# A change to a kernel

A Trainium2 kernel in Tile for eight cores. Each change is traced through the code before it is run; then its result is given, and at the end why.

## The inputs

From the reference program:

~~~python
D_MODEL = 1024
BATCH = 1
SEQ = 512
DEPTH = 1
N_HEADS = 16
HEAD_DIM = 64
N_KV = 4
HPG = N_HEADS // N_KV
ATTN_DIM = N_HEADS * HEAD_DIM
KV_DIM = N_KV * HEAD_DIM
CMP_BLOCK = 32
CMP_STRIDE = 16
CMP_HIDDEN = 256
SEL_BLOCK = 64
N_SEL = 16
WINDOW = 512
Q_BLOCK = 128
FORCE_BONUS = 1e4
LRU_WIDTH = 1024
LRU_BLOCKS = 16
LRU_BW = LRU_WIDTH // LRU_BLOCKS
CONV_W = 4
LRU_C = 8.0
D_FF = -(-8 * D_MODEL // 768) * 256
IN_DIM = ATTN_DIM + 6 * KV_DIM + 3 * N_HEADS + 2 * LRU_WIDTH + 2 * D_MODEL
EPS = 1e-6
kernel_name = "hybrid_nsa_rglru_gated_block"
~~~

The reference program's inputs, by name, type and shape, before any split over the cores:

~~~text
x: bfloat16 [1, 512, 1024]
norm1_g: bfloat16 [1, 1024]
w_in: bfloat16 [1, 1024, 6704]
q_norm_g: bfloat16 [1, 64]
k_norm_g: bfloat16 [1, 3, 64]
cmp_pos_k: bfloat16 [1, 32, 64]
cmp_w1_k: bfloat16 [1, 32, 64, 256]
cmp_b1_k: bfloat16 [1, 256]
cmp_w2_k: bfloat16 [1, 256, 64]
cmp_b2_k: bfloat16 [1, 64]
cmp_pos_v: bfloat16 [1, 32, 64]
cmp_w1_v: bfloat16 [1, 32, 64, 256]
cmp_b1_v: bfloat16 [1, 256]
cmp_w2_v: bfloat16 [1, 256, 64]
cmp_b2_v: bfloat16 [1, 64]
conv_w: bfloat16 [1, 4, 1, 1024]
conv_b: bfloat16 [1, 1024]
lru_wa: bfloat16 [1, 16, 64, 64]
lru_ba: bfloat16 [1, 1024]
lru_wi: bfloat16 [1, 16, 64, 64]
lru_bi: bfloat16 [1, 1024]
lru_lambda: bfloat16 [1, 1024]
w_o_attn: bfloat16 [1, 1024, 1024]
w_o_lru: bfloat16 [1, 1024, 1024]
w_out: bfloat16 [1, 1024, 1024]
norm2_g: bfloat16 [1, 1024]
w_gate: bfloat16 [1, 1024, 2816]
w_up: bfloat16 [1, 1024, 2816]
w_down: bfloat16 [1, 2816, 1024]
~~~

## The kernel

This version passes the check below. Parts that the changes do not touch are left out, as marked.

~~~python
import numpy as np
import ml_dtypes
import concourse.bass as bass
from concourse import mybir
C8 = ("core_a", "core_b", "hbm")
A = mybir.ActivationFunctionType
ALU = mybir.AluOpType
BF = mybir.dt.bfloat16
F16 = mybir.dt.float16
F32 = mybir.dt.float32
EPS = 1e-6
NH = 2
TH = 512 // NH
QT = TH // 128
# ... lines 15 to 31 left out
def _tables():
    p = np.arange(128)
    ident = np.eye(128, dtype=np.float32)
    bones = np.zeros((128, 128), np.float32)
    bones[:64, :64] = 1.0 / 64
    bones[64:, 64:] = 1.0 / 64
    cend = np.arange(31) * 16 + 31
    cb = np.concatenate([ident, bones], 1).astype(ml_dtypes.bfloat16)
    kk = np.arange(-384, 128)
    krel = np.where(kk[None, :] <= p[:, None], kk[None, :], -1e32).astype(np.float32)
    tq = np.arange(4)[None, :, None] * 128 + p[:, None, None]
    crel = np.where(cend[None, None, :] <= tq, cend[None, None, :], -1e32).astype(np.float32)
    tt = np.zeros((128, 32), np.float32)
    tt[:31, :31] = np.eye(31)
    tt[31, :31] = 1.0
    cf = np.concatenate([krel, crel.reshape(128, 124), tt], 1).astype(np.float32)
    sl = np.power(2.0, -8.0 * np.arange(1, 17) / 16).astype(np.float32)
    per = np.zeros((8, 128, 2), np.float32)
    for c in range(8):
        per[c] = -sl[2 * c:2 * c + 2]
# ... lines 52 to 69 stand in the diff
        self.cc = cc
        self.sems = list(cc.sems)
    def __call__(self, ev, src, pattern, how="repeat"):
        s = self.sems.pop(0)
        n = self.cc.remote_dma_broadcast_einops(ev, src, remote_sem=s, **{how: pattern})
        self.cc.wait_inc(s, n, acquire=[ev])
def kernel(tc, ins, outs):
    nc = tc.nc
    cb_np, cf_np, per_np = _tables()
    cb_d = nc.inline_tensor(cb_np, name="tab_cb")
    cf_d = nc.inline_tensor(cf_np, name="tab_cf")
    per_d = nc.inline_tensor(per_np, name="tab_per")
    V, S, P, T, D = nc.vector, nc.scalar, nc.gpsimd, nc.tensor, nc.sync
    with tc.sbuf_pool(name="w", bufs=1) as wp, tc.sbuf_pool(name="t", bufs=2) as tp, \
            tc.psum_pool(name="ps", bufs=1) as pp:
        def W(shape, dt, name):
            return wp.tile(shape, dt, name=name)
        ev_l = W([128, 8, 512], BF, "ev_l")
        ev = {"l": ev_l}
        for h in range(NH):
            ev["a", h] = W([128, 8, TH], BF, f"ev_a{h}")
            ev["m", h] = W([128, 8, TH], BF, f"ev_m{h}")
            ev["x", h] = W([128, 8, TH], BF, f"ev_x{h}")
            ev["s", h] = W([128, 8, QT], F32, f"ev_s{h}")
            for f in range(3):
                ev["g", h, f] = W([128, 8, TH], BF, f"ev_g{h}{f}")
            for u in range(QT):
                ev["o", h, u] = W([128, 8, 128], BF, f"ev_o{h}{u}")
        with tc.collective(replica_groups=[list(range(8))], shared_outs=[e[:] for e in ev.values()],
                           sems=len(ev)) as cc:
            _body(tc, ins, outs, W, tp, pp, ev, _Exchange(cc), cb_d, cf_d, per_d)
def _body(tc, ins, outs, W, tp, pp, ev, xchg, cb_d, cf_d, per_d):
    nc = tc.nc
    V, S, P, T, D = nc.vector, nc.scalar, nc.gpsimd, nc.tensor, nc.sync
    def tmp(shape, dt, name, bufs=2, tag=None):
        return tp.tile(shape, dt, name=name, tag=tag or name, bufs=bufs)
    def k1(shape, dt, name):
        return tmp(shape, dt, name, 10, "k1")
    def big(shape, dt, name):
        return tmp(shape, dt, name, 3, "big")
    def wt(name):
        return tmp([128, 8, 128], BF, name, 7, "wt")
    def mm(shape=(128, 512), dt=F32):
        return pp.tile(list(shape), dt, name="mm", tag="mm", bufs=6)
    def after(inst, other):
        tc.add_manual_dep(inst.ins, other.ins.name, mybir.DependencyInfo(
            mybir.DependencyClass.Sync, mybir.DependencyReason.DATA), reason="group activation tables")
    pid = D.partition_id()
    grp = pid // 2
    def small(name, shape, src, dt=BF):
        t = W(shape, dt, name)
        D.dma_start(out=t[:], in_=src)
        return t
    def col1(src):
        return src.rearrange("(p o) -> p o", o=1)
    def wcols(name, c0):
        t = wt(name)
        D.dma_start(out=t[:], in_=win[:, :, bass.ds(pid * 128 + c0, 128)])
        return t
    def kvpair(t, j0, j1):
        for a, j in enumerate((j0, j1)):
            D.dma_start(out=t[:, :, 64 * a:64 * a + 64], in_=win[:, :, bass.ds(grp * 64 + 1024 + 256 * j, 64)])
    def wload(t, src):
        D.dma_start(out=t[:], in_=src)
        return t
    win = ins["w_in"][0].rearrange("(k p) n -> p k n", p=128)
    x_sb = big([128, 4, 1024], BF, "x_sb")
    xin = ins["x"][0].rearrange("(i p) d -> p i d", p=128)
    D.dma_start(out=x_sb[:, 0], in_=xin[:, 0])
    cb = W([128, 256], BF, "cb")
    D.dma_start(out=cb[:], in_=cb_d[:])
    ident, bones = cb[:, 0:128], cb[:, 128:256]
    for i in range(1, 4):
        D.dma_start(out=x_sb[:, i], in_=xin[:, i])
    g1 = small("g1", [128, 8], ins["norm1_g"][0].rearrange("(k p) -> p k", p=128))
    wq = wcols("wq", 0)
    gq = W([128, 1], BF, "gq")
    for h in range(2):
        D.dma_start(out=gq[64 * h:64 * h + 64], in_=col1(ins["q_norm_g"][0]))
    gk = small("gk", [128, 1], ins["k_norm_g"][0, 1:3].rearrange("a (p o) -> (a p) o", o=1))
    wkk = wt("wkk")
    kvpair(wkk, 2, 4)
    lam = small("lam", [128, 1], col1(ins["lru_lambda"][0]))
    wl = wcols("wl", 2608)
    cw = small("cw", [128, 4], ins["conv_w"][0, :, 0, :].rearrange("i p -> p i"))
    cbias = small("cbias", [128, 1], col1(ins["conv_b"][0]))
    wkc = wt("wkc")
    kvpair(wkc, 0, 1)
    pos = {}
    for n in "kv":
        pos[n] = small("pos" + n, [16, 128], ins["cmp_pos_" + n][0].rearrange("(j l) d -> j (l d)", l=2))
    war = small("war", [128, 64], ins["lru_wa"][0].rearrange("b k j -> (b k) j"))
    wir = small("wir", [128, 64], ins["lru_wi"][0].rearrange("b k j -> (b k) j"))
    ba = small("ba", [128, 1], col1(ins["lru_ba"][0]))
    bi = small("bi", [128, 1], col1(ins["lru_bi"][0]))
    per = small("per", [128, 2], per_d[bass.ds(pid, 1)].rearrange("a p n -> (a p) n"), F32)
    cf = small("cf", [128, 668], cf_d[:], F32)
    krel, crel, tt = cf[:, 0:512], cf[:, 512:636], cf[:, 636:668]
    wg_l = wcols("wg_l", 3632)
    wv = W([128, 8, 134], BF, "wv")
    kvpair(wv, 3, 5)
    D.dma_start(out=wv[:, :, 128:134], in_=win[:, :, bass.ds(pid * 6 + 2560, 6)])
    w1, w2, b1 = {}, {}, {}
    for n in "kv":
        w1[n] = big([128, 16, 256], BF, "w1" + n)
        D.dma_start(out=w1[n][:], in_=ins["cmp_w1_" + n][0].rearrange("(j l) d f -> (l d) j f", l=2))
        b1[n] = small("b1" + n, [128, 2], ins["cmp_b1_" + n][0].rearrange("(h p) -> p h", p=128))
    for n in "kv":
        w2[n] = W([128, 2, 128], BF, "w2" + n)
        for h in range(2 if n == "k" else 1):
            D.dma_start(out=w2[n][:, :, 64 * h:64 * h + 64],
                        in_=ins["cmp_w2_" + n][0].rearrange("(h p) d -> p h d", p=128))
    wm = [wcols("wm0", 4656)]
    wm.append(wcols("wm1", 5680))
    wol = wload(wt("wol"), ins["w_o_lru"][0].rearrange("(k p) n -> p k n", p=128))
    gc = W([128, 1], BF, "gc")
    b2k = W([128, 1], BF, "b2k")
    for h in range(2):
        r = slice(64 * h, 64 * h + 64)
        D.dma_start(out=gc[r], in_=col1(ins["k_norm_g"][0, 0]))
        D.dma_start(out=b2k[r], in_=col1(ins["cmp_b2_k"][0]))
    b2v = small("b2v", [1, 64], ins["cmp_b2_v"][:, :])
    woa = wload(wt("woa"), ins["w_o_attn"][0].rearrange("(k p) n -> p k n", p=128))
    xo = small("xo", [128, 4, 128], xin[:, :, bass.ds(pid * 128, 128)])
    g2 = small("g2", [128, 1], col1(ins["norm2_g"][0]))
    wout = wload(wt("wout"), ins["w_out"][0].rearrange("(k p) n -> p k n", p=128))
    wga = wload(big([128, 8, 352], BF, "wga"), ins["w_gate"][0].rearrange("(k p) n -> p k n", p=128))
    wup = wload(big([128, 8, 352], BF, "wup"), ins["w_up"][0].rearrange("(k p) n -> p k n", p=128))
    wdn = big([128, 8, 3, 128], BF, "wdn")
    wds = ins["w_down"][0].rearrange("(r q) n -> q r n", q=352)
    for f, (f0, fn) in enumerate(((0, 128), (128, 128), (256, 96))):
        D.dma_start(out=wdn[0:fn, :, f], in_=wds[f0:f0 + fn])
    hT = W([128, 8, 512], F16, "hT")
    wai = W([128, 2, 128], BF, "wai")
    P.memset(wai[:], 0.0)
    epst = W([128, 1], F32, "epst")
    V.memset(epst[:], EPS)
    mhalf = W([128, QT], F32, "mhalf")
    V.memset(mhalf[:], -0.5)
    ones = W([128, 128], BF, "ones")
    V.memset(ones[:], 1.0)
    onesf = W([128, 128], F32, "onesf")
    P.memset(onesf[:], 1.0)
    zw = W([128, 512], BF, "zw")
    V.memset(zw[:], 0.0)
    pw = mm()
    for _ in range(14):
        T.matmul(pw[:], zw[:, 0:128], zw[:], start=True, stop=True)
    S.preload_act_table_set("natural_log_exp_and_others")
    ssa = W([128, 4], F32, "ssa")
    ssb = W([128, 4], F32, "ssb")
# ... lines 221 to 256 stand in the diff
            last = T.matmul(p[:], w[:, k], hT[:, k], start=k == 0, stop=k == 7)
        return p
    gqs = W([128, 1], F32, "gqs")
    P.tensor_scalar(gqs[:], gq[:], -0.125, None, op0=ALU.mult)
    sp = W([128, 6], F32, "sp")
    P.tensor_scalar(sp[:, 0:1], lam[:], -1.0, 0.0, op0=ALU.mult, op1=ALU.max)
    cbf = W([128, 1], F32, "cbf")
    P.tensor_copy(cbf[:], cbias[:])
    hb = W([128, 2], F32, "hb")
    P.tensor_scalar(hb[:, 0:1], ba[:], 0.5, None, op0=ALU.mult)
    P.tensor_scalar(hb[:, 1:2], bi[:], 0.5, None, op0=ALU.mult)
    for a, raw in enumerate((war, wir)):
        for b in range(2):
            r = slice(64 * b, 64 * b + 64)
            P.tensor_copy(wai[r, a, r], raw[r])
    dgc = k1([128, 4, 128], BF, "dgc")
    for i in range(4):
        P.tensor_scalar(dgc[:, i], ident, cw[:, i:i + 1], None, op0=ALU.mult)
    S.activation(sp[:, 1:2], lam[:], A.Abs)
    S.activation(sp[:, 1:2], sp[:, 1:2], A.Exp, scale=-1.0)
    S.activation(sp[:, 1:2], sp[:, 1:2], A.Ln, bias=1.0)
    P.tensor_tensor(sp[:, 2:3], sp[:, 0:1], sp[:, 1:2], op=ALU.add)
    P.tensor_scalar(sp[:, 3:4], sp[:, 2:3], 4.0, None, op0=ALU.mult)
    P.tensor_scalar(sp[:, 4:5], sp[:, 2:3], -4.0, None, op0=ALU.mult)
    xbp = W([128, 516], BF, "xbp")
    P.memset(xbp[:, 0:4], 0.0)
    kb2 = [W([128, 512], F32, "kb2"), krel]
    cb2 = W([128, 2, 4, 31], F32, "cb2")
    for h in range(2):
# ... lines 286 to 292 stand in the diff
        sq = tmp([128, 512], BF, "sq", 3)
        S.activation(sq[:, :n], p[:, :n], A.Square)
        return sq
    def hn_mean(sq, n=512):
        pm = mm()
        T.matmul(pm[:, :n], bones, sq[:, :n], start=True, stop=True)
        return pm
    def hn_rsqrt(pm, n=512):
        rr = tmp([128, 512], F32, "rr")
        S.activation(rr[:, :n], pm[:, :n], A.Ln, bias=epst[:])
        S.activation(rr[:, :n], rr[:, :n], A.Exp, scale=-0.5)
        return rr
    def hn_scale(p, rr, gain, out, n=512):
        V.scalar_tensor_tensor(out, p[:, :n], gain, rr[:, :n], op0=ALU.mult, op1=ALU.mult)
    vt = W([128, 4, 128], BF, "vt")
    gts = W([128, 4, 6], F32, "gts")
    def values(i2):
        pv = mm([128, 2, 134])
        for i in range(2):
            for k in range(8):
                ti = 2 * i2 + i
                T.matmul(pv[:, i], hT[:, k, 128 * ti:128 * ti + 128], wv[:, k], start=k == 0, stop=k == 7)
        return pv
    def values_out(i2, pv):
        V.tensor_copy(vt[:, 2 * i2:2 * i2 + 2], pv[:, :, 0:128])
        V.tensor_scalar(gts[:, 2 * i2:2 * i2 + 2], pv[:, :, 128:134], -80.0, None, op0=ALU.max)
    hx = W([128, 2, 2, 31], F32, "hx")
    hu = W([128, 2, 2, 31], F32, "hu")
    hid = W([128, 2, 2, 31], BF, "hid")
    kb = [W([128, 16, 32], BF, "kb" + n) for n in "kv"]
    b1f = [W([128, 2], F32, "b1f" + n) for n in "kv"]
    def blocks(pc, a, l, eng):
        src = pc[64 * a:64 * a + 64]
        dst = kb[a][64 * l:64 * l + 64, :, 0:31].rearrange("p j n -> p n j")
        eng(dst[:, :, 0:8], src[:, 0:496].rearrange("p (n j l) -> p l n j", j=8, l=2)[:, l])
        eng(dst[:, :, 8:16], src[:, 16:512].rearrange("p (n j l) -> p l n j", j=8, l=2)[:, l])
    def positions():
        pq = mm([128, 2, 16], BF)
        for a, n in enumerate("kv"):
            T.transpose(pq[:, a], pos[n][:], ident[0:16, 0:16])
        return pq
    def positions_out(pq):
# ... lines 335 to 356 stand in the diff
        V.tensor_tensor(hu[:], hu[:], hx[:], op=ALU.mult)
        V.tensor_scalar(hu[:], hu[:], -27.0, None, op0=ALU.max)
    def gelu_act():
        S.activation(hu[:], hu[:], A.Exp, scale=-1.5957691216057308)
        S.activation(hu[:], hu[:], A.Ln, bias=1.0)
        S.activation(hu[:], hu[:], A.Exp, scale=-1.0)
    def gelu_out():
        V.tensor_tensor(hid[:], hx[:], hu[:], op=ALU.mult)
    kcb = W([128, 32], F32, "kcb")
    kcT = W([128, 32], F16, "kcT")
    vc = W([32, 64], BF, "vc")
    def compressed_k():
        pkc = mm([128, 32])
        for f in range(2):
            T.matmul(pkc[:, 0:31], w2["k"][:, f], hid[:, 0, f], start=f == 0, stop=f == 1)
        return pkc
    def compressed_v():
        pvc = mm([32, 64])
        for f in range(2):
            T.matmul(pvc[0:31], hid[:, 1, f], w2["v"][:, f, 0:64], start=f == 0, stop=False)
        T.matmul(pvc[0:31], ones[0:1, 0:31], b2v[:], start=False, stop=True)
        return pvc
    po = [pp.tile([128, TH], F32, name=f"po{h}", tag=f"po{h}", bufs=1) for h in range(NH)]
    attT = [W([128, TH], BF, f"attT{h}") for h in range(NH)]
    class Item:
        def __init__(self, i, h):
            self.i, self.h, self.n = i, h, 128 * (i + 1)
            self.hf, u = divmod(i, QT)
            self.hr = slice(64 * h, 64 * h + 64)
            self.us = slice(128 * u, 128 * u + 128)
        def scores(self):
            i, n = self.i, self.n
            self.pS = [mm() for _ in range(2)]
            for b in range(2):
                T.matmul(self.pS[b][:, 0:n], qT[self.hr, 128 * i:128 * i + 128], kT[b][self.h][self.hr, 0:n],
                         start=True, stop=True)
        def rowmax(self):
            n = self.n
            self.nm = tmp([128, 2], F32, "nm", 9)
            self.sb = [tmp([128, 512], F32, "sb", 6) for _ in range(2)]
            for b in range(2):
                V.tensor_tensor_reduce(out=self.sb[b][:, 0:n], in0=self.pS[b][:, 0:n], in1=kb2[self.h][:, 512 - n:512],
                                       scale=1.0, scalar=3e38, op0=ALU.add, op1=ALU.min,
# ... lines 400 to 448 left out
    def cmp_rowmax(pscs):
        for h in range(2):
            V.tensor_tensor(sbc[:, h], pscs[h][:, :, 0:31], cb2[:, h], op=ALU.add)
        V.tensor_reduce(nmc[:], sbc[:], axis=mybir.AxisListType.X, op=ALU.min)
        V.tensor_scalar(nmc[:], nmc[:], 1e20, None, op0=ALU.min)
        V.tensor_tensor(sbc[:], sbc[:], wide(nmc), op=ALU.subtract)
    def cmp_exp():
        S.activation(sbc[:], sbc[:], A.Exp, scale=-1.0)
    def cmp_weights():
        V.tensor_reduce(smc[:], sbc[:], axis=mybir.AxisListType.X, op=ALU.add)
        V.tensor_scalar(smc[:], smc[:], 1e-30, None, op0=ALU.max)
        V.reciprocal(smc[:], smc[:])
        for h in range(2):
            V.tensor_tensor(smc[:, h], smc[:, h], gts[:, :, 3 * h:3 * h + 1].rearrange("p i o -> p (i o)"),
                            op=ALU.mult)
        V.tensor_tensor(pbc[:], sbc[:], wide(smc), op=ALU.mult)
    def cmp_trans():
        pct = mm([32, 2, 512], BF)
        for h in range(2):
            for i in range(4):
                T.transpose(pct[0:31, h, 128 * i:128 * i + 128], pbc[:, h, i], ident)
        return pct
    def att_end(hf):
        for h in range(2):
            hr = slice(64 * h, 64 * h + 64)
            T.matmul(po[hf][hr], vc[0:31], ptc[0:31, h, hf * TH:hf * TH + TH], start=False, stop=True)
    def att_out(hf):
        V.tensor_copy(attT[hf][:], po[hf][:])
        xchg(ev["a", hf][:], attT[hf][:], "R p f -> S p R f")
    it = [Item(i, h) for i in range(4) for h in range(2)]
    qT = W([128, 512], F16, "qT")
    kk = W([128, 512], F16, "kk")
    ksw = W([128, 512], F16, "ksw")
    kT = [[kk, ksw], [ksw, kk]]
    xc = W([128, 512], BF, "xc")
    gg = W([128, 512], BF, "gg")
    th = [W([128, 512], F32, f"th{a}") for a in range(2)]
    z = W([128, 512], F32, "z")
    av = W([128, 512], F32, "av")
# ... lines 488 to 494 stand in the diff
    elem = {"DVE": V, "POOL": P}
    cp = {"DVE": V.tensor_copy, "ACT": S.copy}
    def step(f):
        steps[f.__name__] = f
        return f
    def keep(name, f):
        def run(e):
            v[name] = f()
        steps[name] = run
    keep("pq", lambda: proj(wq))
    keep("pk", lambda: proj(wkk))
    keep("px", lambda: proj(wl))
    keep("pc", lambda: proj(wkc))
# ... lines 508 to 514 stand in the diff
        keep("rr" + n, lambda n=n: hn_rsqrt(v["rm" + n]))
    @step
    def qT_(e):
        hn_scale(v["pq"], v["rrq"], gqs[:], qT[:])
    @step
    def kk_(e):
        hn_scale(v["pk"], v["rrk"], gk[:], kk[:])
    @step
    def ksw_(e):
        V.tensor_copy(ksw[64:128], kk[0:64])
        V.tensor_copy(ksw[0:64], kk[64:128])
    @step
    def T1(e):
        S.preload_act_table_set("gelu_apprx_tanh_and_others")
    @step
    def T2(e):
        S.preload_act_table_set("natural_log_exp_and_others")
    @step
    def T3(e):
        S.preload_act_table_set("silu_and_others")
    @step
    def xbp_(e):
        cp[e](xbp[:, 4:516], v["px"][:])
    for a in range(2):
        for l in range(2):
            steps[f"bl{a}{l}"] = lambda e, a=a, l=l: blocks(v["pc"], a, l, cp[e])
    @step
    def conv(e):
        v["conv"] = mm()
        for i in range(4):
            T.matmul(v["conv"][:], dgc[:, i], xbp[:, 1 + i:513 + i], start=i == 0, stop=i == 3)
    @step
    def xc_(e):
        if e == "DVE":
            V.tensor_scalar(xc[:], v["conv"][:], cbias[:], None, op0=ALU.add)
        else:
            S.activation(xc[:], v["conv"][:], A.Identity, bias=cbf[:])
    @step
    def gg_(e):
        S.activation(gg[:], v["pg"][:], A.Gelu_apprx_tanh)
    def gate_proj(a):
        p = mm()
        T.matmul(p[:], wai[:, a], xc[:], start=True, stop=True)
        return p
    for a in "01":
        keep("pr" + a, lambda a=int(a): gate_proj(a))
        steps["th" + a] = lambda e, a=a: S.activation(th[int(a)][:], v["pr" + a][:], A.Tanh, scale=0.5,
                                                      bias=hb[:, int(a):int(a) + 1])
    @step
    def z_(e):
        S.activation(z[:], th[0][:], A.Tanh, scale=sp[:, 3:4], bias=sp[:, 3:4])
    @step
    def t1a(e):
        P.tensor_tensor(t1[:], th[1][:], xc[:], op=ALU.mult)
    @step
    def t1b(e):
        P.tensor_tensor(t1[:], t1[:], xc[:], op=ALU.add)
        for a, n in enumerate("kv"):
            P.tensor_copy(b1f[a][:], b1[n][:])
    @step
    def t1c(e):
        elem[e].tensor_tensor(t1[:], t1[:], om[:], op=ALU.mult)
    @step
    def av_(e):
        S.activation(av[:], th[0][:], A.Exp, scale=sp[:, 4:5], bias=sp[:, 4:5])
    @step
    def om1(e):
        S.activation(om[:], av[:], A.Square)
    @step
    def om2(e):
        V.scalar_tensor_tensor(om[:], om[:], 1.0, z[:], op0=ALU.add, op1=ALU.mult)
        V.tensor_scalar(om[:], om[:], 1e-18, None, op0=ALU.max)
    @step
    def om3(e):
        S.activation(om[:], om[:], A.Ln, scale=0.25)
        S.activation(om[:], om[:], A.Exp, scale=0.5)
    @step
    def scan(e):
        V.tensor_tensor_scan(hsc[:], av[:], t1[:], 0.0, ALU.mult, ALU.add)
    @step
    def lru_o_(e):
        elem[e].tensor_tensor(lru_o[:], hsc[:], gg[:], op=ALU.mult)
        xchg(ev["l"][:], lru_o[:], "R p f -> S p R f")
    keep("pos", positions)
# ... lines 599 to 607 stand in the diff
    steps["gact"] = lambda e: gelu_act()
    steps["gout"] = lambda e: gelu_out()
    keep("pkc", compressed_k)
    keep("pvc", compressed_v)
    steps["kcb"] = lambda e: V.tensor_scalar(kcb[:, 0:31], v["pkc"][:, 0:31], b2k[:], None, op0=ALU.add)
    keep("csq", lambda: hn_square(kcb, 31))
    keep("crm", lambda: hn_mean(v["csq"], 31))
    keep("crr", lambda: hn_rsqrt(v["crm"], 31))
    steps["kcT"] = lambda e: hn_scale(kcb, v["crr"], gc[:], kcT[:, 0:31], 31)
    steps["vc"] = lambda e: V.tensor_copy(vc[0:31], v["pvc"][0:31])
    keep("csc", cmp_scores)
    steps["crow"] = lambda e: cmp_rowmax(v["csc"])
    steps["cexp"] = lambda e: cmp_exp()
    steps["cw"] = lambda e: cmp_weights()
    keep("ctr", cmp_trans)
    for h in range(2):
        steps[f"ptc{h}"] = lambda e, h=h: cp[e](ptc[0:31, h], v["ctr"][0:31, h])
    @step
    def gte(e):
        S.activation(gts[:], gts[:], A.Exp, scale=-1.0)
    @step
    def gtr(e):
        V.tensor_scalar(gts[:], gts[:], 1.0, None, op0=ALU.add)
        V.reciprocal(gts[:], gts[:])
    @step
    def open_(e):
        for h in range(NH):
            T.matmul(po[h][:], zw[:, 0:128], zw[:, 0:TH], start=True, stop=False)
    for n, one in enumerate(it):
        steps[f"sc{n}"] = lambda e, o=one: o.scores()
        steps[f"rw{n}"] = lambda e, o=one: o.rowmax()
        steps[f"ex{n}"] = lambda e, o=one: o.exps()
        steps[f"we{n}"] = lambda e, o=one: o.weights()
        for b, c in enumerate("ab"):
            steps[f"dg{c}{n}"] = lambda e, o=one, b=b: o.diag(b, elem[e])
            steps[f"e{c}{n}"] = lambda e, o=one, b=b: o.evict(b, cp[e])
        steps[f"tr{n}"] = lambda e, o=one: o.trans()
        steps[f"va{n}"] = lambda e, o=one: o.values()
# ... lines 646 to 658 stand in the diff
        for i in range(4):
            T.transpose(p[:, 128 * i:128 * i + 128], xo[:, i], ident)
        return p
    keep("xo", own_x)
# ... lines 663 to 673 stand in the diff
            T.matmul(p[:], zw[:, 0:128], zw[:], start=True, stop=True)
    def half(hf):
        return slice(hf * TH, hf * TH + TH)
    ml = [W([128, TH], F32, f"ml{h}") for h in range(NH)]
# ... lines 678 to 814 stand in the diff
~~~

## The check

Each version is built for the chip and then run in the instruction-level simulator with its race detector on. The run must end, and the outputs must be finite and agree with the reference within bounds. A version can fail by a data race, a semaphore race, a deadlock, NaN or inf, wrong values, a read of memory that it has not written, or a refusal by the build. The simulator fills memory that was never written with NaN and refuses most reads of bytes that still belong to an earlier tile. Tile gives a tile its slot at its first write; tiles of one tag take their slots in the order in which the code first writes them, while other ready work may be reordered; a deadlock over slots is found when the kernel is built.

## Change 1, to the kernel above

~~~diff
--- before.py
+++ after.py
@@ -52,18 +52,23 @@
     return cb, cf, per
 ORDER = """
     pq/PE pk/PE sqq/ACT rmq/PE sqk/ACT px/PE rrq/ACT qT/DVE rmk/PE xbp/DVE pos/PE rrk/ACT pc/PE posc/DVE T1/ACT
-    kk/DVE conv/PE bl10/DVE bl00/ACT bl01/DVE pg/PE xc/ACT ksw/DVE bl11/DVE pr0/PE gg/ACT sc3/PE sc7/PE th0/ACT
-    rw3/DVE pr1/PE z/ACT rw7/DVE val0/PE th1/ACT val1/PE vt0/DVE T2/ACT t1a/POOL sc1/PE vt1/DVE sc6/PE t1b/POOL
-    av/ACT rw1/DVE hid1/PE gte/ACT om1/ACT gtr/DVE ex1/ACT om2/DVE ex3/ACT hid0/PE we1/DVE hs1/DVE dgb1/POOL
-    om3/ACT we3/DVE dga1/POOL rw6/DVE dga3/POOL ex7/ACT t1c/POOL ht1/PE pm1/PE hs0/DVE hb1/DVE dgb3/DVE ex6/ACT
-    scan/DVE we7/DVE ht0/PE tr3/PE mgr1/ACT hb0/DVE dgb7/POOL tr1/PE we6/DVE open/PE ea1/ACT sc0/PE eb3/ACT
-    gin/DVE dgb6/POOL ea3/ACT eb1/ACT dga6/POOL va3/PE va1/PE lru_o/DVE tr6/PE gact/ACT dga7/DVE sc2/PE rw0/DVE
-    ea6/ACT gout/DVE tr7/PE rw2/DVE eb6/ACT pkc/PE ex0/ACT kcb/DVE va6/PE ea7/DVE pvc/PE csq/ACT sc4/PE eb7/ACT
-    vc/DVE we0/DVE crm/PE rw4/DVE crr/ACT dgb0/POOL xo/PE va7/PE ex2/ACT dga0/POOL sc5/PE kcT/DVE tr0/PE rw5/DVE
-    csc/PE eb0/ACT ex4/ACT we2/DVE pm0/PE crow/DVE dgb2/POOL ex5/ACT dga2/POOL we4/DVE xoT/DVE cexp/ACT we5/DVE
-    dga4/POOL ea0/ACT mgr0/ACT cw/DVE va0/PE dga5/POOL tr2/PE eb2/ACT dgb4/POOL T3/ACT dgb5/POOL tr4/PE ea2/DVE
-    ctr/PE eb4/DVE tr5/PE ptc1/ACT ptc0/DVE va2/PE ea5/DVE ea4/ACT ae0/PE eb5/ACT aT0/DVE va4/PE mg/ACT va5/PE
-    ae1/PE aT1/DVE
+    kk/DVE conv/PE bl10/DVE bl01/ACT ksw/DVE pg/PE bl00/DVE xc/ACT bl11/ACT pr0/PE gg/ACT sc5/PE th0/ACT pr1/PE
+    rw5/DVE sc6/PE th1/ACT hid0/PE rw6/DVE z/ACT t1a/POOL T2/ACT sc7/PE hb0/DVE hid1/PE t1b/POOL rw7/DVE ex5/ACT
+    val1/PE hb1/DVE gin/DVE ex6/ACT val0/PE vt1/DVE sc4/PE vt0/DVE gact/ACT pm0/PE rw4/DVE gte/ACT av/ACT gtr/DVE
+    ex4/ACT gout/DVE we6/DVE we5/DVE pvc/PE dga6/POOL pkc/PE vc/DVE pm1/PE kcb/DVE dgb6/POOL mgc0/DVE om1/ACT
+    dga5/POOL csq/ACT we4/DVE ex7/ACT dgb5/POOL om2/DVE dgb4/POOL crm/PE tr5/PE mgc1/DVE crr/ACT xo/PE ea5/ACT
+    open/PE we7/DVE tr6/PE om3/ACT kcT/DVE xoT/DVE dga7/POOL csc/PE dgb7/POOL dga4/DVE crow/DVE ea6/ACT t1c/POOL
+    eb5/ACT mgs1/ACT W3/PE tr7/PE scan/DVE va5/PE eb6/DVE cexp/ACT lru_o/POOL ea7/ACT cw/DVE W5/PE tr4/PE eb7/ACT
+    sc2/PE eb4/ACT va6/PE mgs0/ACT va7/PE ea4/DVE ctr/PE rw2/DVE va4/PE ptc1/DVE sc1/PE ptc0/DVE ex2/ACT sc3/PE
+    sc0/PE rw1/DVE ae1/PE aT1/DVE ex1/ACT rw0/DVE W2/PE pl1/PE we2/DVE rw3/DVE ex0/ACT dga2/POOL dgb2/POOL we1/DVE
+    pl0/PE ex3/ACT ml1/DVE dgb1/POOL dga1/DVE we0/DVE pa1/PE ml0/DVE dga0/POOL T3/ACT we3/DVE dgb0/POOL dga3/DVE
+    tr1/PE dgb3/POOL ma1/DVE tr2/PE ea1/DVE tr0/PE eb1/ACT mb1/DVE ea2/ACT tr3/PE ea0/DVE eb2/ACT va1/PE ea3/DVE
+    eb3/ACT va2/PE eb0/DVE va3/PE va0/PE ae0/PE aT0/DVE W3/PE px1/PE mine1/DVE x21/DVE W2/PE pa0/PE xh1/DVE
+    sqx1/ACT pss1/PE ms1/DVE ma0/DVE mb0/DVE W3/PE gu12/PE rs1/DVE pw1/POOL dr1/DVE spr1/PE px0/PE rb1/ACT
+    gr12/DVE ur12/DVE sg12/ACT gu10/PE x20/DVE mine0/DVE sqx0/ACT xh0/DVE at12/DVE pss0/PE gu11/PE ms0/DVE
+    gr10/DVE ur10/DVE sg10/ACT rs0/DVE at10/DVE pw0/POOL gu00/PE gr11/DVE ur11/DVE sg11/ACT dr0/DVE at11/DVE
+    spr0/PE gu01/PE rb0/ACT ur00/DVE gr00/DVE sg00/ACT at00/DVE gu02/PE gr01/DVE ur01/DVE sg01/ACT at01/DVE
+    dn10/PE gr02/DVE ur02/DVE sg02/ACT at02/DVE dn11/PE fo10/DVE fo11/DVE dn01/PE dn00/PE fo01/DVE fo00/DVE
 """
 class _Exchange:
     def __init__(self, cc):
@@ -221,36 +226,58 @@
     r1 = W([128, 4], F32, "r1")
     dgr = k1([128, 4, 128], F16, "dgr")
     g1f = W([128, 8], F32, "g1f")
-    for i in range(4):
+    tot = W([128, 4], F32, "tot")
+    P.tensor_copy(g1f[:], g1[:])
+    M = mybir.EngineType
+    start = tc.manual_schedule(engines={M.PE, M.Activation, M.DVE})
+    start.__enter__()
+    def square(i):
         ja = tmp([128, 512], BF, "ja", 3, "sq")
         S.activation(ja[:], x_sb[:, i, 0:512], A.Square, accum_out=ssa[:, i:i + 1])
         jb = tmp([128, 512], BF, "jb", 3, "sq")
         V.tensor_tensor_reduce(out=jb[:], in0=x_sb[:, i, 512:1024], in1=x_sb[:, i, 512:1024], scale=1.0,
                                scalar=0.0, op0=ALU.mult, op1=ALU.add, accum_out=ssb[:, i:i + 1])
-        ci = slice(i, i + 1)
-        V.tensor_scalar(ssb[:, ci], ssb[:, ci], 1.0 / 1024, EPS, op0=ALU.mult, op1=ALU.add)
-        S.activation(r1[:, ci], ssa[:, ci], A.Ln, scale=1.0 / 1024, bias=ssb[:, ci])
-        S.activation(r1[:, ci], r1[:, ci], A.Exp, scale=-0.5)
-        V.tensor_scalar(dgr[:, i], ident, r1[:, ci], None, op0=ALU.mult)
-    P.tensor_copy(g1f[:], g1[:])
-    for i2 in range(2):
-        for k2 in range(4):
-            pt = mm([128, 2, 256])
+    def rms1(i2):
+        c = slice(2 * i2, 2 * i2 + 2)
+        V.tensor_tensor(tot[:, c], ssa[:, c], ssb[:, c], op=ALU.add)
+        S.activation(r1[:, c], tot[:, c], A.Ln, scale=1.0 / 1024, bias=epst[:])
+        S.activation(r1[:, c], r1[:, c], A.Exp, scale=-0.5)
+    def diag1(i2):
+        for i in (2 * i2, 2 * i2 + 1):
+            V.tensor_scalar(dgr[:, i], ident, r1[:, i:i + 1], None, op0=ALU.mult)
+    def turn(i2, k2):
+        pt = mm([128, 2, 256])
+        for a in range(2):
+            for i in range(2):
+                ti, k = 2 * i2 + i, 2 * k2 + a
+                T.matmul(pt[:, a, 128 * i:128 * i + 128], x_sb[:, ti, 128 * k:128 * k + 128], dgr[:, ti],
+                         start=True, stop=True)
+        return pt
+    def turned(i2, k2, pt):
+        ts = slice(256 * i2, 256 * i2 + 256)
+        if k2 % 2 == 0:
+            V.tensor_tensor(hT[:, 2 * k2:2 * k2 + 2, ts], pt[:],
+                            g1[:, 2 * k2:2 * k2 + 2].rearrange("p (a o) -> p a o", o=1).broadcast_to([128, 2, 256]),
+                            op=ALU.mult)
+        else:
             for a in range(2):
-                for i in range(2):
-                    ti = 2 * i2 + i
-                    k = 2 * k2 + a
-                    T.matmul(pt[:, a, 128 * i:128 * i + 128], x_sb[:, ti, 128 * k:128 * k + 128], dgr[:, ti],
-                             start=True, stop=True)
-            ts = slice(256 * i2, 256 * i2 + 256)
-            if k2 % 2 == 0:
-                V.tensor_tensor(hT[:, 2 * k2:2 * k2 + 2, ts], pt[:],
-                                g1[:, 2 * k2:2 * k2 + 2].rearrange("p (a o) -> p a o", o=1).broadcast_to([128, 2, 256]),
-                                op=ALU.mult)
-            else:
-                for a in range(2):
-                    k = 2 * k2 + a
-                    S.activation(hT[:, k, ts], pt[:, a], A.Copy, scale=g1f[:, k:k + 1])
+                k = 2 * k2 + a
+                S.activation(hT[:, k, ts], pt[:, a], A.Copy, scale=g1f[:, k:k + 1])
+    square(0)
+    square(1)
+    rms1(0)
+    square(2)
+    diag1(0)
+    square(3)
+    p0 = [turn(0, k2) for k2 in range(4)]
+    turned(0, 0, p0[0])
+    rms1(1)
+    diag1(1)
+    for k2 in range(1, 4):
+        turned(0, k2, p0[k2])
+    for k2 in range(4):
+        turned(1, k2, turn(1, k2))
+    start.__exit__(None, None, None)
     def proj(w):
         p = mm()
         for k in range(8):
@@ -286,7 +313,6 @@
         P.tensor_scalar(kb2[h][:], krel, per[:, h:h + 1], None, op0=ALU.mult)
     for h in range(2):
         P.tensor_scalar(cb2[:, h].rearrange("p a b -> p (a b)"), crel, per[:, h:h + 1], None, op0=ALU.mult)
-    M = mybir.EngineType
     manual = tc.manual_schedule(engines={M.PE, M.Activation, M.DVE, M.Pool})
     manual.__enter__()
     def hn_square(p, n=512):
@@ -335,22 +361,14 @@
         for a in range(2):
             V.tensor_copy(kb[a][:, :, 31:32].rearrange("p j o -> p (j o)"), pq[:, a])
     def hidden(a):
-        ph = mm([32, 256])
-        for j in range(16):
-            T.matmul(ph[:], kb[a][:, j], w1["kv"[a]][:, j], start=j == 0, stop=j == 15)
+        ph = mm([128, 2, 32])
+        for f in range(2):
+            for j in range(16):
+                T.matmul(ph[:, f], w1["kv"[a]][:, j, 128 * f:128 * f + 128], kb[a][:, j], start=j == 0, stop=j == 15)
         return ph
-    def hidden_out(ph, copy):
-        hs = tmp([32, 256], F32, "hs")
-        copy(hs[:], ph[:])
-        return hs
-    def hidden_t(a, hs):
-        pht = mm([128, 2, 32])
+    def hidden_bias(a, ph):
         for f in range(2):
-            T.matmul(pht[:, f, 0:31], hs[:, 128 * f:128 * f + 128], tt[0:32, 0:31], start=True, stop=True)
-        return pht
-    def hidden_bias(a, pht):
-        for f in range(2):
-            V.tensor_scalar(hx[:, a, f], pht[:, f, 0:31], b1f[a][:, f:f + 1], None, op0=ALU.add)
+            V.tensor_scalar(hx[:, a, f], ph[:, f, 0:31], ph[:, f, 31:32], b1f[a][:, f:f + 1], op0=ALU.add, op1=ALU.add)
     def gelu_in():
         V.tensor_tensor(hu[:], hx[:], hx[:], op=ALU.mult)
         V.tensor_scalar(hu[:], hu[:], 0.044715, 1.0, op0=ALU.mult, op1=ALU.add)
@@ -488,7 +506,7 @@
     om = W([128, 512], F32, "om")
     t1, hsc = th[1], z
     lru_o = W([128, 512], BF, "lru_o")
-    mgr = [W([128, 512], F16, f"mgr{a}") for a in range(2)]
+    mgr = [W([128, 512], F32, f"mgr{a}") for a in range(2)]
     mg = [W([128, 512], BF, f"mg{a}") for a in range(2)]
     v = {}
     steps = {}
@@ -508,7 +526,13 @@
     keep("pg", lambda: proj(wg_l))
     for a in "01":
         keep("pm" + a, lambda a=int(a): proj(wm[a]))
-        steps["mgr" + a] = lambda e, a=a: cp[e](mgr[int(a)][:], v["pm" + a][:])
+        steps["mgc" + a] = lambda e, a=a: V.tensor_scalar(mgr[int(a)][:], v["pm" + a][:], -43.0, 1e4, op0=ALU.max,
+                                                          op1=ALU.min)
+        steps["mgs" + a] = lambda e, a=int(a): merge_gate(a)
+    def merge_gate(a):
+        S.activation(mgr[a][:], mgr[a][:], A.Exp, scale=-1.0)
+        S.activation(mgr[a][:], mgr[a][:], A.Ln, bias=1.0)
+        S.activation(mg[a][:], mgr[a][:], A.Exp, scale=-1.0)
     for n in "qk":
         keep("sq" + n, lambda n=n: hn_square(v["p" + n]))
         keep("rm" + n, lambda n=n: hn_mean(v["sq" + n]))
@@ -599,9 +623,7 @@
     steps["posc"] = lambda e: positions_out(v["pos"])
     for a in "01":
         keep("hid" + a, lambda a=int(a): hidden(a))
-        steps["hs" + a] = lambda e, a=a: v.__setitem__("hs" + a, hidden_out(v["hid" + a], cp[e]))
-        keep("ht" + a, lambda a=a: hidden_t(int(a), v["hs" + a]))
-        steps["hb" + a] = lambda e, a=a: hidden_bias(int(a), v["ht" + a])
+        steps["hb" + a] = lambda e, a=a: hidden_bias(int(a), v["hid" + a])
         keep("val" + a, lambda a=int(a): values(a))
         steps["vt" + a] = lambda e, a=a: values_out(int(a), v["val" + a])
     steps["gin"] = lambda e: gelu_in()
@@ -646,13 +668,9 @@
     for h in range(NH):
         steps[f"ae{h}"] = lambda e, h=h: att_end(h)
         steps[f"aT{h}"] = lambda e, h=h: att_out(h)
-    @step
-    def mg_(e):
-        for a in range(2):
-            S.activation(mg[a][:], mgr[a][:], A.Tanh, scale=0.5)
     xoT = W([128, 512], BF, "xoT")
     xog = th[0]
-    g2h = W([128, 1], F32, "g2h")
+    g2f = W([128, 1], F32, "g2f")
     idf = W([128, 128], F32, "idf")
     def own_x():
         p = mm([128, 512], BF)
@@ -663,11 +681,7 @@
     @step
     def xoT_(e):
         V.tensor_copy(xoT[:], v["xo"][:])
-        P.tensor_scalar(g2h[:], g2[:], 0.5, None, op0=ALU.mult)
-        P.tensor_copy(idf[:], ident)
-    for entry in ORDER.split():
-        name, e = entry.split("/")
-        steps.get(name, steps.get(name + "_"))(e)
+        V.tensor_scalar(xog[:], xoT[:], g2f[:], None, op0=ALU.mult)
     def warm(n):
         p = mm()
         for _ in range(n):
@@ -678,137 +692,127 @@
     x2 = [W([128, TH], F32, f"x2_{h}") for h in range(NH)]
     mine_x = [W([128, TH], BF, f"mine_x{h}") for h in range(NH)]
     mine_s = [W([128, QT], F32, f"mine_s{h}") for h in range(NH)]
-    pl, pa, px2, pss, rb, s2, dr = {}, {}, {}, {}, {}, {}, {}
+    xh = [W([128, 2, TH], BF, f"xh{h}") for h in range(NH)]
+    ats = [[W([128, TH], BF, f"at{h}{f}") for f in range(3)] for h in range(NH)]
+    for h in range(NH):
+        P.memset(ats[h][2][96:128], 0.0)
+    P.tensor_copy(g2f[:], g2[:])
+    P.tensor_copy(idf[:], ident)
     def colproj(w, src):
         p = mm([128, TH])
         for k in range(8):
             T.matmul(p[:], w[:, k], src(k), start=k == 0, stop=k == 7)
         return p
-    def merge_l(hf):
-        pl[hf] = colproj(wol, lambda k: ev["l"][:, k, half(hf)])
-    def merge_l_out(hf):
-        V.scalar_tensor_tensor(ml[hf][:], mg[1][:, half(hf)], 1.0, pl[hf][:], op0=ALU.add, op1=ALU.mult)
-    def merge_a(hf):
-        pa[hf] = colproj(woa, lambda k: ev["a", hf][:, k])
-    def merge_out(hf):
-        ma = k1([128, TH], F32, "ma")
-        V.scalar_tensor_tensor(ma[:], mg[0][:, half(hf)], 1.0, pa[hf][:], op0=ALU.add, op1=ALU.mult)
-        mb = tmp([128, TH], BF, "mb")
-        V.tensor_tensor(mb[:], ma[:], ml[hf][:], op=ALU.add)
-        xchg(ev["m", hf][:], mb[:], "R p f -> S p R f")
-    def out_x(hf):
-        px2[hf] = colproj(wout, lambda k: ev["m", hf][:, k])
-    def out_x_out(hf):
-        V.scalar_tensor_tensor(mine_x[hf][:], px2[hf][:], g2h[:], xog[:, half(hf)], op0=ALU.mult, op1=ALU.add)
-        xchg(ev["x", hf][:], mine_x[hf][:], "R p f -> S p R f")
-        V.scalar_tensor_tensor(x2[hf][:], px2[hf][:], 0.5, xoT[:, half(hf)], op0=ALU.mult, op1=ALU.add)
-    def ssq(hf):
-        sq = tmp([128, TH], BF, "sqx")
-        S.activation(sq[:], x2[hf][:], A.Square)
-        pss[hf] = mm([128, QT])
-        for u in range(QT):
-            T.matmul(pss[hf][:, u:u + 1], sq[:, 128 * u:128 * u + 128], ones[:, 0:1], start=True, stop=True)
-        V.tensor_copy(mine_s[hf][:], pss[hf][:])
-        xchg(ev["s", hf][:], mine_s[hf][:], "R p f -> S p R f")
     FT = [(0, 128), (128, 128), (256, 96)]
-    def rms_sum(hf):
-        s2[hf] = tmp([128, QT], F32, "s2")
-        V.tensor_reduce(s2[hf][:], ev["s", hf][:].rearrange("p r u -> p u r"), axis=mybir.AxisListType.X, op=ALU.add)
-        P.tensor_scalar(s2[hf][:], s2[hf][:], 1.0 / 1024, EPS, op0=ALU.mult, op1=ALU.add)
-        P.tensor_tensor(s2[hf][:], s2[hf][:], mhalf[:], op=ALU.pow)
-    def rms_diag(hf):
-        dr[hf] = k1([128, QT, 128], F32, "dr")
-        for u in range(QT):
-            V.tensor_scalar(dr[hf][:, u], idf[:], s2[hf][:, u:u + 1], None, op0=ALU.mult)
-    def rms_spread(hf):
-        pr = mm([128, TH])
-        T.matmul(pr[:], onesf[:], dr[hf][:].rearrange("p a b -> p (a b)"), start=True, stop=True)
-        rb[hf] = k1([128, TH], F32, "rb")
-        S.copy(rb[hf][:], pr[:])
-    def gate_up(hf, f):
-        f0, fn = FT[f]
-        pg = mm([128, TH])
-        for k in range(8):
-            T.matmul(pg[0:fn], wga[:, k, f0:f0 + fn], ev["x", hf][:, k], start=k == 0, stop=k == 7)
-        pu = mm([128, TH])
-        for k in range(8):
-            T.matmul(pu[0:fn], wup[:, k, f0:f0 + fn], ev["x", hf][:, k], start=k == 0, stop=k == 7)
-        return pg, pu
-    def scaled(hf, f, pgu):
-        pg, pu = pgu
-        fn = FT[f][1]
-        gr = k1([128, TH], F32, "gr")
-        V.tensor_tensor(gr[0:fn], pg[0:fn], rb[hf][0:fn], op=ALU.mult)
-        sg = tmp([128, TH], BF, "sg")
-        S.activation(sg[0:fn], gr[0:fn], A.Silu)
-        ur = k1([128, TH], F32, "ur")
-        V.tensor_tensor(ur[0:fn], pu[0:fn], rb[hf][0:fn], op=ALU.mult)
-        return sg, ur
-    def act(hf, f, su):
-        fn = FT[f][1]
-        at = ats[hf][f]
-        V.tensor_tensor(at[0:fn], su[0][0:fn], su[1][0:fn], op=ALU.mult)
-        xchg(ev["g", hf, f][:], at[:], "R p f -> S p R f")
-    xh = [W([128, 2, TH], BF, f"xh{hf}") for hf in range(NH)]
-    def split_x2(hf):
-        V.tensor_copy(xh[hf][:, 0], x2[hf][:])
-        V.tensor_tensor(xh[hf][:, 1], x2[hf][:], xh[hf][:, 0], op=ALU.subtract)
-    def down(hf, u):
-        us = slice(128 * u, 128 * u + 128)
-        pf = mm([128, 128])
-        for r in range(2):
-            T.matmul(pf[:], xh[hf][:, r, us], ident, start=r == 0, stop=False)
-        for f, (_, fn) in enumerate(FT):
-            for r in range(8):
-                T.matmul(pf[:], ev["g", hf, f][0:fn, r, us], wdn[0:fn, r, f], start=False, stop=f == 2 and r == 7)
-        fo = W([128, 128], BF, f"fo{hf}{u}")
-        V.tensor_copy(fo[:], pf[:])
-        e = ev["o", hf, u]
-        xchg(e[:], fo[:], "R p f -> S p R f")
-        t0 = hf * TH + 128 * u
-        D.dma_start(out=outs[0][0, t0:t0 + 128], in_=e[:].rearrange("p r f -> p (r f)"))
-    ats = [[W([128, TH], BF, f"at{hf}{f}") for f in range(3)] for hf in range(NH)]
-    for hf in range(NH):
-        P.memset(ats[hf][2][96:128], 0.0)
-    merge_l(0)
-    merge_l(1)
-    merge_l_out(0)
-    merge_l_out(1)
-    V.tensor_scalar(xog[:], xoT[:], g2[:], None, op0=ALU.mult)
-    warm(2)
-    merge_a(0)
-    warm(1)
-    merge_a(1)
-    merge_out(0)
-    merge_out(1)
-    warm(6)
-    out_x(0)
-    out_x_out(0)
-    warm(2)
-    out_x(1)
-    ssq(0)
-    out_x_out(1)
-    warm(2)
-    ssq(1)
-    split_x2(0)
-    warm(2)
-    g00 = gate_up(0, 0)
-    rms_sum(0)
-    rms_diag(0)
-    rms_spread(0)
-    rms_sum(1)
-    su = scaled(0, 0, g00)
-    g01 = gate_up(0, 1)
-    rms_diag(1)
-    act(0, 0, su)
-    rms_spread(1)
-    act(0, 1, scaled(0, 1, g01))
-    act(0, 2, scaled(0, 2, gate_up(0, 2)))
-    for f in range(3):
-        act(1, f, scaled(1, f, gate_up(1, f)))
-        if f == 0:
-            split_x2(1)
-    for hf in range(NH):
-        for u in range(QT):
-            down(hf, u)
+    class Half:
+        def __init__(self, hf):
+            self.hf, self.sl = hf, half(hf)
+            self.g, self.sg, self.ur, self.pf = {}, {}, {}, {}
+        def pl(self):
+            self.ppl = colproj(wol, lambda k: ev["l"][:, k, self.sl])
+        def ml(self):
+            V.tensor_tensor(ml[self.hf][:], mg[1][:, self.sl], self.ppl[:], op=ALU.mult)
+        def pa(self):
+            self.ppa = colproj(woa, lambda k: ev["a", self.hf][:, k])
+        def ma(self):
+            self.tma = k1([128, TH], F32, "ma")
+            V.tensor_tensor(self.tma[:], mg[0][:, self.sl], self.ppa[:], op=ALU.mult)
+        def mb(self):
+            mb = tmp([128, TH], BF, "mb")
+            V.tensor_tensor(mb[:], self.tma[:], ml[self.hf][:], op=ALU.add)
+            xchg(ev["m", self.hf][:], mb[:], "R p f -> S p R f")
+        def px(self):
+            self.ppx = colproj(wout, lambda k: ev["m", self.hf][:, k])
+        def mine(self):
+            m = mine_x[self.hf]
+            V.scalar_tensor_tensor(m[:], self.ppx[:], g2f[:], xog[:, self.sl], op0=ALU.mult, op1=ALU.add)
+            xchg(ev["x", self.hf][:], m[:], "R p f -> S p R f")
+        def x2(self):
+            V.tensor_tensor(x2[self.hf][:], self.ppx[:], xoT[:, self.sl], op=ALU.add)
+        def sqx(self):
+            self.sq = tmp([128, TH], BF, "sqx")
+            S.activation(self.sq[:], x2[self.hf][:], A.Square)
+        def pss(self):
+            self.ss = mm([128, QT])
+            for u in range(QT):
+                T.matmul(self.ss[:, u:u + 1], self.sq[:, 128 * u:128 * u + 128], ones[:, 0:1], start=True, stop=True)
+        def ms(self):
+            V.tensor_copy(mine_s[self.hf][:], self.ss[:])
+            xchg(ev["s", self.hf][:], mine_s[self.hf][:], "R p f -> S p R f")
+        def rs(self):
+            self.s2 = tmp([128, QT], F32, "s2")
+            V.tensor_reduce(self.s2[:], ev["s", self.hf][:].rearrange("p r u -> p u r"), axis=mybir.AxisListType.X,
+                            op=ALU.add)
+        def pw(self):
+            P.tensor_scalar(self.s2[:], self.s2[:], 1.0 / 1024, EPS, op0=ALU.mult, op1=ALU.add)
+            P.tensor_tensor(self.s2[:], self.s2[:], mhalf[:], op=ALU.pow)
+        def dr(self):
+            self.d = k1([128, QT, 128], F32, "dr")
+            for u in range(QT):
+                V.tensor_scalar(self.d[:, u], idf[:], self.s2[:, u:u + 1], None, op0=ALU.mult)
+        def spr(self):
+            self.pr = mm([128, TH])
+            T.matmul(self.pr[:], onesf[:], self.d[:].rearrange("p a b -> p (a b)"), start=True, stop=True)
+        def rb(self):
+            self.r = k1([128, TH], F32, "rb")
+            S.copy(self.r[:], self.pr[:])
+        def xh(self):
+            t = xh[self.hf]
+            V.tensor_copy(t[:, 0], x2[self.hf][:])
+            V.tensor_tensor(t[:, 1], x2[self.hf][:], t[:, 0], op=ALU.subtract)
+        def gu(self, f):
+            f0, fn = FT[f]
+            self.g[f] = [mm([128, TH]) for _ in range(2)]
+            for p, w in zip(self.g[f], (wga, wup)):
+                for k in range(8):
+                    T.matmul(p[0:fn], w[:, k, f0:f0 + fn], ev["x", self.hf][:, k], start=k == 0, stop=k == 7)
+        def gr(self, f):
+            fn = FT[f][1]
+            self.tgr = k1([128, TH], F32, "gr")
+            V.tensor_tensor(self.tgr[0:fn], self.g[f][0][0:fn], self.r[0:fn], op=ALU.mult)
+            self.sg[f] = self.tgr
+        def sgs(self, f):
+            fn = FT[f][1]
+            gr, self.sg[f] = self.sg[f], tmp([128, TH], BF, "sg", 3)
+            S.activation(self.sg[f][0:fn], gr[0:fn], A.Silu)
+        def urs(self, f):
+            fn = FT[f][1]
+            self.ur[f] = k1([128, TH], F32, "ur")
+            V.tensor_tensor(self.ur[f][0:fn], self.g[f][1][0:fn], self.r[0:fn], op=ALU.mult)
+        def at(self, f):
+            fn, a = FT[f][1], ats[self.hf][f]
+            V.tensor_tensor(a[0:fn], self.sg[f][0:fn], self.ur[f][0:fn], op=ALU.mult)
+            xchg(ev["g", self.hf, f][:], a[:], "R p f -> S p R f")
+        def dn(self, u):
+            us = slice(128 * u, 128 * u + 128)
+            self.pf[u] = mm([128, 128])
+            for r in range(2):
+                T.matmul(self.pf[u][:], xh[self.hf][:, r, us], ident, start=r == 0, stop=False)
+            for f, (_, fn) in enumerate(FT):
+                for r in range(8):
+                    T.matmul(self.pf[u][:], ev["g", self.hf, f][0:fn, r, us], wdn[0:fn, r, f], start=False,
+                             stop=f == 2 and r == 7)
+        def fo(self, u):
+            fo = W([128, 128], BF, f"fo{self.hf}{u}")
+            V.tensor_copy(fo[:], self.pf[u][:])
+            e = ev["o", self.hf, u]
+            xchg(e[:], fo[:], "R p f -> S p R f")
+            t0 = self.hf * TH + 128 * u
+            D.dma_start(out=outs[0][0, t0:t0 + 128], in_=e[:].rearrange("p r f -> p (r f)"))
+    for h in range(NH):
+        o = Half(h)
+        for n in "pl ml pa ma mb px mine x2 sqx pss ms rs pw dr spr rb xh".split():
+            steps[f"{n}{h}"] = lambda e, f=getattr(o, n): f()
+        for n, m in (("gu", "gu"), ("gr", "gr"), ("sg", "sgs"), ("ur", "urs"), ("at", "at")):
+            for f in range(3):
+                steps[f"{n}{h}{f}"] = lambda e, g=getattr(o, m), f=f: g(f)
+        for n in ("dn", "fo"):
+            for u in range(QT):
+                steps[f"{n}{h}{u}"] = lambda e, g=getattr(o, n), u=u: g(u)
+    for entry in ORDER.split():
+        name, e = entry.split("/")
+        if name[0] == "W":
+            warm(int(name[1:]))
+        else:
+            steps.get(name, steps.get(name + "_"))(e)
     manual.__exit__(None, None, None)
~~~

### Trace

1. The diff, hunk by hunk.
 - `ORDER`: a new sequence of steps for PE, ACT, DVE and Pool. It now runs to the end of the kernel and has `W<n>` entries for `warm`. In its steps it decides the order in which slots of tags "mm", "k1", "sb" and "sg" are taken, and the program order of every read and write.
 - Opening: `square`, `rms1`, `diag1`, `turn`, `turned` in a manual schedule `start`; new tile `tot`; up to 6 "mm" slots.
 - `M = mybir.EngineType` moves earlier.
 - `hidden` and `hidden_bias`: one PSUM tile [128, 2, 32] replaces `hs`, `tt` and `pht`. Column 31 becomes a pointer scalar.
 - `mgr` F16 to F32; `mgc`, `mgs`, `merge_gate` replace `mgr` copies and `mg_`.
 - `hs`, `ht` steps go; `hb` reads `hid`.
 - `g2h` becomes `g2f`; `xog` is written in `xoT_`; the old ORDER loop goes.
 - Tail: class `Half`, steps per half, and the loop over ORDER at the end.

2. Opening. `pw` takes mm slot 1, `p0` slots 2 to 5, and `turn(1, 0)` slot 6. `turn(1, 1)` needs `pw`'s slot, which has no reader after its 14 matmuls; `turn(1, 2)` needs `p0[0]`, read by `turned(0, 0, p0[0])` earlier in code. Does PE wait on a DVE instruction behind it? `turn(1, 0)` needs `diag1(1)`, which stands after `turned(0, 0, ...)` and needs only `square` and `rms1`. No cycle. `tot[:, c]` is written by `V.tensor_tensor(tot[:, c], ssa[:, c], ssb[:, c], ...)` before ACT reads it. `epst` is memset above, and `g1f` is written by `P.tensor_copy(g1f[:], g1[:])` before `start` opens. Closed.

3. PSUM use in `hidden`. Two groups share one bank: f=0 with j=0..15, then f=1 with j=0..15, each with `start=j == 0`. The Trainium skill's PSUM page says that a `first_mm` clears written-bits over the whole bank but leaves data. Does the second start damage the first group? The f=0 sum has finished (`stop=j == 15`), and no later f=0 matmul adds to it, so only its data matters. Shapes: stationary `w1[...][:, j, 128 * f:128 * f + 128]` is 128 by 128, moving `kb[a][:, j]` is 128 by 32, output 128 by 32. Closed.

4. The position column. `hidden` reads all 32 columns of `kb`. Columns 0 to 30 come from `blocks` for (a, l) in all four combinations: `bl10`, `bl01`, `bl00`, `bl11` stand before `hid0`. Column 31 comes from `positions_out`, step `posc`, in the first ORDER line. All written before `hid0/PE`. Closed.

5. Operands of `V.tensor_scalar(hx[:, a, f], ph[:, f, 0:31], ph[:, f, 31:32], b1f[a][:, f:f + 1], ...)`. One tensor input is in PSUM; the same page says that pointer scalars do not count against the limit of one PSUM tensor. Both pointer scalars are F32, so they share a dtype, as the Trainium skill's Vector pages require of two in one instruction. The form is legal, so the question is who has written each one.

6. Writers of `b1f`. The tiles are made by `b1f = [W([128, 2], F32, "b1f" + n) for n in "kv"]`, which writes nothing. The only printed write is inside `t1b`: `for a, n in enumerate("kv"): P.tensor_copy(b1f[a][:], b1[n][:])`. That body is not in any hunk, so it is unchanged. Where does `t1b` stand in the new ORDER? The second and third lines read: `sc6/PE th1/ACT hid0/PE rw6/DVE z/ACT t1a/POOL T2/ACT sc7/PE hb0/DVE hid1/PE t1b/POOL rw7/DVE`. So `hb0/DVE` comes before `t1b/POOL`.

 In the old ORDER, `t1b/POOL` stood before `hb1/DVE` and `hb0/DVE`, so the read followed the write. Now `hidden_bias(0, v["hid0"])` is issued while neither `b1f` tile has had any write.

7. Could dependency tracking mend this? Tile derives read-after-write from accesses in code order. At `hb0` the history of `b1f[0]` is empty, so the read has no writer to wait for; the copy in `t1b` that follows is seen as a write after that read. A slot is given at the first write, so at `hb0` the tile has not even got its place. On every schedule the read precedes the write: the edge between them can only point from read to write. `b1[0]`, the loaded BF tile, is a different buffer and `hb0` does not name it. `hb1/DVE` stands after `t1b/POOL` and is sound.

8. Might the omitted lines write `b1f`? Lines 15 to 31 come before `_tables` and cannot reach a local of `_body`. Lines 400 to 448 lie in the `Item` methods and the compression-score helpers; what they hold cannot be read, but the printed copy in `t1b` is a full write of both tiles, made where the conversion to F32 is needed.

9. Does anything fail earlier? mm tiles by ORDER: `pq`, `pk`, `rmq`, `px`, `rmk`, `pos` fill six. In code order `rrq`, `qT` and `xbp`, the last readers of `rmq`, `pq` and `px`, stand before `pc`, and `kk`, that of `pk`, before `conv`: four slots for `pc`, `conv`, `pg` and `pr0`. `sc5` needs two more: `rmk` and `pos` are read by `rrk` and `posc`. `pr1` needs one more: the four `bl` steps of `pc` are earlier. `sc6` needs two: `conv` and `pg` are read by `xc` and `gg`. `hid0` needs one: `pr0` is read by `th0`; `sc7` needs two: those of `sc5` are read by `rw5`. Every release stands earlier in code, so no slot deadlock precedes `hb0`.

10. Merge gates. `mgc0/DVE` follows `pm0/PE`, and `mgc1` follows `pm1`. `mgs` follows each, and writes `mg` before `ml` and `ma` read it. Clamping at -43 keeps the exponential finite in F32. Closed.

11. `xog = th[0]`. `xoT_` overwrites it after `z/ACT` and `av/ACT`, its last readers, and Tile orders that in code order. `g2f` and `idf` are copied before the ORDER loop, which now stands at the end. Closed.

12. Names in `Half`. Method `xh` uses `xh[self.hf]`, and method `ml` uses `ml[self.hf]`; a method body does not see class names, so these reach the enclosing lists. `gr` stores `self.sg[f] = self.tgr`, and `sgs` swaps it for the BF tile before `at`. In ORDER `gr12 ur12 sg12 ... at12` respects that. For the second half `ms1` precedes `rs1`, then `pw1 dr1 spr1 rb1`. Closed.

13. Weighing. One fault is certain and independent of schedule: `hb0/DVE` reads `b1f[0]` before `t1b/POOL`, its only printed writer. Depending on where the read is caught, it could also surface as NaN through `hx` or as a scheduling complaint at the build, but its nature is a read of memory that nothing has written. The forecast is a failure by that read.

Verdict before the run: it reads memory that it has not written, or goes out of bounds (chance of passing: 4 in 100).

### Result

The version read memory that it had not written, or went out of bounds.

~~~text
concourse.bass_interp.WorkerFailure: Worker process crashed during simulation: 1 (exit code 1), 2 (exit code 1), 3 (exit code 1), 4 (exit code 1), 5 (exit code 1), 6 (exit code 1), 7 (exit code 1), 8 (exit code 1)
Worker 1 raised RuntimeError: Attempt to read data for sbuf tensor b1fk_380 (id: 102) accessed memory that's uninitialized
(The other workers' errors are in this exception's `raised`, and on stderr.)
~~~

## Trying a fix

Step 6 already found this fault. The message's `b1fk_380` is `b1f[0]`, the tile named "b1f" + "k", which `hb0/DVE` reads before `t1b/POOL` copies it. The repair must supply both copies before ORDER runs; beside the tile definition they depend only on the loaded `b1`, leaving the new order intact.

~~~diff
--- before.py
+++ after.py
@@ -348,4 +348,6 @@
     kb = [W([128, 16, 32], BF, "kb" + n) for n in "kv"]
     b1f = [W([128, 2], F32, "b1f" + n) for n in "kv"]
+    for a, n in enumerate("kv"):
+        P.tensor_copy(b1f[a][:], b1[n][:])
     def blocks(pc, a, l, eng):
         src = pc[64 * a:64 * a + 64]
@@ -594,6 +596,4 @@
     def t1b(e):
         P.tensor_tensor(t1[:], t1[:], xc[:], op=ALU.add)
-        for a, n in enumerate("kv"):
-            P.tensor_copy(b1f[a][:], b1[n][:])
     @step
     def t1c(e):
~~~

Both `b1f` tiles are now written ahead of every ORDER step, so `hb0` and `hb1` each have a writer to wait for. The two Pool copies wait only for the `b1` loads, which need no slot freed by Pool, and they add no tile. What remains is a fault later in the new tail or in the left-out `Item` lines; the printed steps show writers before readers and at most six live "mm" tiles, so a pass is likely. Chance of passing: 84 in 100.

The patched version passed the check.

The run confirms the patched version in the simulator; it was not run on a chip. The patch cures the fault and keeps the new `ORDER`. Pool now has both copies ahead of `t1a`, but `P.tensor_copy(g2f[:], g2[:])` already stood before the ORDER loop and waits for a load that stands later in the code than those of `b1`. The try says that the repair must supply both copies before ORDER runs; that asks too much, since only the copy for k had to move, and only ahead of `hb0`. Copies on DVE at the head of `hidden_bias` would also do. The forecast's "at most six live "mm" tiles" rests partly on a guess at the left-out `trans` and `cmp_scores`.

## Why change 1 failed

Tile derives a dependency from accesses already traced, so a tile's first write has to stand before its first read in code order. The rule comes from the message and from the code's order. Before the change, `t1b/POOL` stood ahead of both `hb1/DVE` and `hb0/DVE` in `ORDER`, and that place alone protected the two bias reads. A chip would be harmed too (not run): the code orders no write before the read, so the hidden bias for k would be whatever bytes lay there.

The trace in hindsight. The forecast was right. Steps 6 and 7 decided it. The failing run settles step 8's doubt about lines 400 to 448: nothing there had written the tile before the read. It also settles step 13's choice between NaN, a build complaint and an unwritten read, and bears out step 9 that the build got past the slots. That run ended at the read, so it did not test what steps 10 to 12 say of later order and values; the patched version ran through those parts and passed. Two details are wrong, without effect on the verdict. Step 6 places its quotation in the second and third lines of `ORDER`, but all of it stands in the third, counting the line that begins `pq/PE` as the first. Step 7 writes `b1[0]`, but `b1` is a dict, so the loaded tile is `b1["k"]`.

To carry over. When a change reorders a list of named steps, check for each tile that a listed step reads that its writer, which may be a side copy inside a step named for something else, as here in `t1b`, still comes earlier in code order, whether in the list or ahead of it.
